# A change to a kernel

A Trainium2 kernel in Tile. Each change is traced through the code before it is run; then its result is given, and at the end why.

## The inputs

From the reference program:

~~~python
D_MODEL = 1024
BATCH = 1
SEQ = 256
DEPTH = 1
CTX_LEN = 256
GRID_W = 64
EPS = 1e-6
ATT_HEADS = 8
ATT_KV_HEADS = 2
ATT_GROUP = ATT_HEADS // ATT_KV_HEADS
HEAD_DIM = 64
WINDOW = 128
ATT_BLOCK = 128
ROPE_BASE = 10000.0
AXIS_ROT = HEAD_DIM // 2
GLA_HEADS = 4
GLA_DK = 64
GLA_DV = 128
GLA_RANK = 16
GLA_TAU = 16.0
GLA_CHUNK = 64
N_EXPERTS = 32
TOP_K = 4
D_FF = D_MODEL
SWIGLU_ALPHA = 1.702
SWIGLU_LIMIT = 7.0
MOE_BLOCK = 256
ATT_W = ATT_HEADS * HEAD_DIM
ATT_KV_W = ATT_KV_HEADS * HEAD_DIM
GLA_K_W = GLA_HEADS * GLA_DK
GLA_V_W = GLA_HEADS * GLA_DV
IN_SPLITS = (ATT_W, ATT_KV_W, ATT_KV_W, GLA_K_W, GLA_K_W, GLA_V_W, GLA_V_W, GLA_RANK, GLA_RANK, D_MODEL, D_MODEL)
C_IN = sum(IN_SPLITS)
kernel_name = 'hybrid_swa_gla_moe_dit_layer'
_drawn_inputs = setup_inputs
def setup_inputs(seed: int = 0) -> dict:
    key = jax.random.key(seed)
    ks = jax.random.split(key, 26)
    D = D_MODEL
    def nrm(k, shape, scale):
        return jax.random.normal(k, shape, jnp.float32) * scale
    return {
        'x': nrm(ks[0], (BATCH, SEQ, D), 1.0),
        'c': nrm(ks[1], (BATCH, D), 1.0),
        'ctx': nrm(ks[2], (BATCH, CTX_LEN, D), 1.0),
        'c_ctx': nrm(ks[3], (D,), 1.0),
        'w_mod': nrm(ks[4], (DEPTH, D, 6 * D), 0.5 * D ** -0.5),
        'b_mod': nrm(ks[5], (DEPTH, 6 * D), 0.02),
        'norm1': 1.0 + nrm(ks[6], (DEPTH, D), 0.02),
        'norm2': 1.0 + nrm(ks[7], (DEPTH, D), 0.02),
        'w_in': nrm(ks[8], (DEPTH, D, C_IN), D ** -0.5),
        'q_norm': 1.0 + nrm(ks[9], (DEPTH, HEAD_DIM), 0.02),
        'k_norm': 1.0 + nrm(ks[10], (DEPTH, HEAD_DIM), 0.02),
        'attn_sink': nrm(ks[11], (DEPTH, ATT_HEADS), 0.5),
        'w_alpha_f': nrm(ks[12], (DEPTH, GLA_RANK, GLA_K_W), GLA_RANK ** -0.5),
        'b_alpha_f': nrm(ks[13], (DEPTH, GLA_K_W), 0.1),
        'w_alpha_b': nrm(ks[14], (DEPTH, GLA_RANK, GLA_K_W), GLA_RANK ** -0.5),
        'b_alpha_b': nrm(ks[15], (DEPTH, GLA_K_W), 0.1),
        'gla_norm': 1.0 + nrm(ks[16], (DEPTH, GLA_DV), 0.02),
        'w_branch_attn': nrm(ks[17], (DEPTH, ATT_W, D), ATT_W ** -0.5),
        'w_branch_gla': nrm(ks[18], (DEPTH, GLA_V_W, D), GLA_V_W ** -0.5),
        'w_out': nrm(ks[19], (DEPTH, D, D), D ** -0.5),
        'w_router': nrm(ks[20], (DEPTH, D, N_EXPERTS), D ** -0.5),
        'b_router': nrm(ks[21], (DEPTH, N_EXPERTS), 0.01),
        'w_exp_in': nrm(ks[22], (DEPTH, N_EXPERTS, D, 2 * D_FF), D ** -0.5),
        'b_exp_in': nrm(ks[23], (DEPTH, N_EXPERTS, 2 * D_FF), 0.02),
        'w_exp_out': nrm(ks[24], (DEPTH, N_EXPERTS, D_FF, D), D_FF ** -0.5),
        'b_exp_out': nrm(ks[25], (DEPTH, N_EXPERTS, D), 0.02),
    }
def setup_inputs(seed=0):
    import zlib
    import numpy as np
    out = dict(_drawn_inputs(seed))
    spreads = {}
    factors = {'norm1': 5.628,
     'norm2': 14.253,
     'q_norm': 8.0,
     'k_norm': 8.0,
     'attn_sink': 8.0,
     'w_alpha_f': 3.387,
     'b_alpha_f': 7.138,
     'w_alpha_b': 2.835,
     'b_alpha_b': 6.562,
     'gla_norm': 8.0,
     'b_router': 50.217,
     'b_exp_in': 31.187,
     'b_exp_out': 64.0}
    for name, (base, spread) in spreads.items():
        noise = np.random.default_rng([zlib.crc32(name.encode()), seed]).standard_normal(out[name].shape)
        drawn = base * np.exp(spread * noise) if base else spread * noise
        out[name] = jnp.asarray(drawn.astype(out[name].dtype))
    for name, factor in factors.items():
        out[name] = (out[name] * factor).astype(out[name].dtype)
    return out
~~~

## The kernel

This version passes the check below. Parts that the changes do not touch are left out, as marked.

~~~python
import numpy as np
import concourse.bass as bass
import concourse.tile as tile
from concourse import mybir
from concourse.bass import ds
F32 = mybir.dt.float32
F32R = mybir.dt.float32r
BF16 = mybir.dt.bfloat16
U8 = mybir.dt.uint8
U32 = mybir.dt.uint32
I32 = mybir.dt.int32
AF = mybir.ActivationFunctionType
ALU = mybir.AluOpType
AX = mybir.AxisListType
PSUM = bass.MemoryType.PSUM
DRAM = bass.MemoryType.DRAM
P = 128
D = 1024
KB = D // P
NE = 32
CAP = 64
EPS = 1e-6
LV = (64, 32, 16, 8, 4, 2, 1)
NLV = len(LV)
NLC = 2 * NLV + 1
def _shape_constants():
# ... lines 27 to 36 left out
    iot = np.tile(np.arange(32, dtype=f), (P, 1))
    slot = np.tile(np.arange(1, CAP + 1, dtype=f), (P, 1))
# ... lines 39 to 44 left out
    qf, kf, qb, kb = [], [], [], []
# ... lines 46 to 57 left out
    oth = [tt > ii, tt < ii, np.ones((P, P), bool)]
# ... lines 59 to 62 left out
def layer(tc, t, dbg=None):
# ... lines 64 to 67 left out
    def dump(name, ap):
        if dbg and name in dbg:
            sp.dma_start(dbg[name], ap)
    cst = es.enter_context(tc.tile_pool(name="cst", bufs=1))
    dram = es.enter_context(tc.tile_pool(name="dram", bufs=1, space=DRAM))
    wp = es.enter_context(tc.tile_pool(name="wp", bufs=2))
    NRAW = 4
    split_pool = [None]
    def raw_load(src, name):
        r = wp.tile(list(src.shape), F32, tag="raw", name=name, bufs=NRAW)
        sp.dma_start(r, src)
        return r
    def split(r, name, lo_eng=None):
        h = split_pool[0].tile(list(r.shape), F32R, tag="wh", name=name + "h")
        l = split_pool[0].tile(list(r.shape), F32R, tag="wl", name=name + "l")
        act.activation(h, r, AF.Copy)
        (lo_eng or dve).tensor_sub(l, r, h.bitcast(F32))
        return h, l
    def kchunks(w, c0, n, name):
        out = []
        for q in range(w.shape[0] // 512):
            out.append(raw_load(w[q * 512:(q + 1) * 512, c0:c0 + n].rearrange("(k p) n -> p k n", p=P), f"{name}{q}"))
        return out
    cf = cst.tile([P, 544], F32, name="cf")
    cb = cst.tile([P, 640], BF16, name="cb")
# ... lines 93 to 98 left out
    ones = cst.tile([P, P], F32, name="ones")
    dve.memset(ones, 1.0)
    half = cst.tile([P, 32], F32, name="half")
    dve.memset(half, -0.5)
    def rstd(out, ss, n, tmp):
        dve.tensor_scalar(tmp, ss, 1.0 / n, EPS, op0=ALU.mult, op1=ALU.add)
        pool.tensor_tensor(out, tmp, half[:, 0:out.shape[1]], op=ALU.pow)
    mid, sub = ExitStack(), ExitStack()
    bx = mid.enter_context(tc.tile_pool(name="bx", bufs=1))
    split_pool[0] = mid.enter_context(tc.tile_pool(name="spl", bufs=2))
    mx = sub.enter_context(tc.tile_pool(name="mx", bufs=1, side="right"))
    v2n = [0]
    def v2(shape, name, dt=F32):
        v2n[0] += 1
        return mx.tile(shape, dt, tag="v2", name=f"{name}_{v2n[0]}", bufs=8)
    pj = mid.enter_context(tc.tile_pool(name="pj", bufs=4, space=PSUM))
    ms = mid.enter_context(tc.tile_pool(name="ms", bufs=4, space=PSUM))
    def bank(pool_=None, tag="ms", name="b"):
        return (pool_ or ms).tile([P, 512], F32, tag=tag, name=name)
    sm = mx.tile([P, P], F32, name="sm")
# ... lines 119 to 122 left out
    off, at = {}, 0
# ... lines 124 to 128 left out
    for i in range(4):
        src = t["x"][0] if i < 2 else t["ctx"][0]
        xi = mx.tile([P, D], F32, tag="u4", name=f"xin{i}", bufs=2)
        act.dma_start(xi, src[(i % 2) * P:(i % 2 + 1) * P])
        xt.append(xi)
    cbs = mx.tile([P, 640], F32, tag="sq", name="cbs")
# ... lines 135 to 140 left out
    smT = mx.tile([P, at], F32, name="smT")
    dve.tensor_copy(smT, smp[:, 0:at])
    cs = mx.tile([P, 16], F32, name="cs")
# ... lines 144 to 146 left out
    c4 = mx.tile([P, KB, 4], F32R, name="c4")
# ... lines 148 to 150 left out
    ss = mx.tile([P, 4], F32, name="ss")
    rx = mx.tile([P, 4], F32, name="rx")
    tx = mx.tile([P, 4], F32, name="tx")
    xnT = bx.tile([P, KB, 512], F32, tag="t1", name="xnT")
    for i in range(4):
        sq = mx.tile([P, D], F32, tag="sq", name=f"sq{i}")
# ... lines 157 to 178 left out
    m4 = bx.tile([4, 2 * D], F32, tag="acc", name="m4")
# ... lines 180 to 182 left out
    s4 = mx.tile([4, 2], F32, name="s4")
    act.dma_start(s4, t["s4"])
    mtp = bank(name="mtp")
    for n in range(16):
        pe.matmul(mtp[:, 2 * n:2 * n + 2], m4[:, n * P:(n + 1) * P], s4, start=True, stop=True)
    md = mx.tile([P, 16, 2], F32, name="md")
    ob = off["bm"]
    dve.tensor_tensor(md, mtp[:, 0:32].rearrange("p (n s) -> p n s", s=2),
                      smT[:, ob:ob + 16].unsqueeze(2).to_broadcast([P, 16, 2]), op=ALU.add)
    on = off["n1"]
    dve.scalar_tensor_tensor(md[:, 8:16], md[:, 8:16], 1.0,
                             smT[:, on:on + 8].unsqueeze(2).to_broadcast([P, 8, 2]), op0=ALU.add, op1=ALU.mult)
    hh = bx.tile([P, KB, 512], F32R, tag="hh", name="hh")
    hl = bx.tile([P, KB, 512], F32R, tag="hl", name="hl")
    win = t["w_in"][0]
    for k in range(KB):
        hk = v2([P, 512], "hk")
        for s in range(2):
            dve.tensor_scalar(hk[:, s * 256:(s + 1) * 256], xnT[:, k, s * 256:(s + 1) * 256],
                              md[:, 8 + k, s:s + 1], md[:, k, s:s + 1], op0=ALU.mult, op1=ALU.add)
        act.activation(hh[:, k], hk, AF.Copy)
        dve.tensor_sub(hl[:, k], hk, hh[:, k].bitcast(F32))
    mrow = dram.tile([1, 4 * D], F32, name="mrow")
    bml = t["b_mod"]
    def late_mod(half_):
        name = f"ml{half_}"
        acc = bx.tile([P, 2 * D], F32, tag="acc", name=name)
        c0 = 2 * D * (1 + half_)
        for k in range(KB):
            r = raw_load(wmod[k * P:(k + 1) * P, c0:c0 + 2 * D], f"{name}{k}")
            if k == 0:
                act.activation(acc, r, AF.Copy, scale=csv[:, k, 0:1])
            else:
                act.activation(r, r, AF.Copy, scale=csv[:, k, 0:1])
                pool.tensor_add(acc, acc, r)
            yield
        brow = raw_load(bml[:, c0:c0 + 2 * D], name + "b")
        for n in range(4):
            b = bank(pj, "pj", f"{name}p{n}")
            pe.matmul(b[0:1], ones[:, 0:1], acc[:, n * 512:(n + 1) * 512], start=True, stop=True)
            dve.tensor_add(brow[:, n * 512:(n + 1) * 512], b[0:1], brow[:, n * 512:(n + 1) * 512])
        act.dma_start(mrow[:, c0 - 2 * D:c0], brow)
        yield
    from itertools import chain
    late = chain(late_mod(0), late_mod(1))
    def late_step(n=1):
        for _ in range(n):
            next(late, None)
    def proj(c0, n, tiles, ctx_n, name, evac):
        ch = kchunks(win, c0, n, name)
        bs = [bank(pj, "pj", f"{name}_{i}") for i in tiles]
        for q, r in enumerate(ch):
            for kk in range(4):
                k = 4 * q + kk
                if kk % 2 == 0:
                    h, l = split(r[:, kk:kk + 2], f"{name}{k}")
                for a, w, last in ((hh, h, False), (hh, l, False), (hl, h, True)):
                    for i, b in zip(tiles, bs):
                        m = n if i < 2 else ctx_n
                        pe.matmul(b[:, 0:m], a[:, k, i * P:(i + 1) * P], w[:, kk % 2, 0:m],
                                  start=k == 0 and a is hh and w is h, stop=k == KB - 1 and last)
        for i, b in zip(tiles, bs):
            evac(i, b)
    gk = mx.tile([P, 4, 256], F32, tag="gk", name="gk")
    gv = mx.tile([P, 4, 512], F32, name="gv")
    gq = mx.tile([P, 2, 256], F32, tag="gq", name="gq")
    akv = mx.tile([P, 4, 256], F32, name="akv")
    aq = mx.tile([P, 2, 512], F32, tag="u4", name="aq", bufs=2)
    sgr = mx.tile([P, 2, 512], F32, tag="sq", name="sgr")
    def silu(i, c0, src):
        d = sgr[:, i, c0:c0 + 256]
        act.activation(d, src, AF.Tanh, scale=0.5)
        dve.scalar_tensor_tensor(d, d, 1.0, src, op0=ALU.add, op1=ALU.mult)
    def ev1(i, b):
        act.activation(gk[:, i], b[:, 0:256], AF.Copy)
        dve.tensor_copy(gv[:, i, 0:256], b[:, 256:512])
    def ev2(i, b):
        dve.tensor_copy(gv[:, i, 256:512], b[:, 0:256])
        if i < 2:
            silu(i, 0, b[:, 256:512])
    def ev3(i, b):
        dve.tensor_copy(akv[:, i], b[:, 0:256])
        if i < 2:
            act.activation(gq[:, i], b[:, 256:512], AF.Copy)
    def ev4(i, b):
        act.activation(aq[:, i], b, AF.Copy)
    def ev5(i, b):
        silu(i, 256, b[:, 0:256])
    wlr = mx.tile([P, KB, 32], F32, name="wlr")
    act.dma_start(wlr, win[:, 2304:2336].rearrange("(k p) n -> p k n", p=P))
    wlh = mx.tile([P, 2, KB, 32], F32R, name="wlh")
    pool.tensor_copy(wlh[:, 0], wlr)
    pool.tensor_sub(wlh[:, 1], wlr, wlh[:, 0].bitcast(F32))
    wal = mx.tile([33, 512], F32, name="wal")
    dve.memset(wal, 0.0)
# ... lines 278 to 280 left out
    act.dma_start(wal[32:33, 256:512], t["b_alpha_b"])
    proj(1024, 512, (0, 1, 2, 3), 512, "pa", ev1)
    lrp = bank(name="lrp")
    for k in range(KB):
        for x, (w, a) in enumerate(((0, hh), (0, hl), (1, hh))):
            pe.matmul(lrp[0:32], wlh[:, w, k], a[:, k], start=k == 0 and x == 0, stop=k == KB - 1 and x == 2)
    lrT = mx.tile([33, 512], F32, name="lrT")
    dve.memset(lrT[32:33], 1.0)
    act.activation(lrT[0:32], lrp[0:32], AF.Copy)
    clr = bx.tile([P, 33 * P], F32R, tag="lsg", name="clr")
    cls = [raw_load(t["cl"][:, a:min(a + 2048, 33 * P)], f"cl{a}") for a in range(0, 33 * P, 2048)]
    for j, r in enumerate(cls):
        act.activation(clr[:, j * 2048:j * 2048 + r.shape[1]], r, AF.Copy)
    cmk = mx.tile([P, NLV, P], U8, name="cmk")
    cms = raw_load(t["cm"], "cms")
    pool.tensor_copy(cmk, cms.rearrange("p (l n) -> p l n", l=NLV))
    las = bx.tile([P, 2, 4, 512], F32R, tag="t1", name="las")
    for i in range(4):
        zp = bank(name=f"zp{i}")
        pe.matmul(zp, lrT[:, i * P:(i + 1) * P], wal, start=True, stop=True)
        za = v2([P, 512], "za")
        dve.tensor_scalar(za, zp, -1.0, None, op0=ALU.mult)
        dve.tensor_tensor(za, za, zp, op=ALU.min)
        act.activation(za, za, AF.Exp)
        act.activation(za, za, AF.Ln, bias=1.0)
        dve.scalar_tensor_tensor(za, zp, 0.0, za, op0=ALU.min, op1=ALU.subtract)
        act.activation(las[:, 0, i], za, AF.Copy)
        dve.tensor_sub(las[:, 1, i], za, las[:, 0, i].bitcast(F32))
    proj(1536, 512, (0, 1, 2, 3), 256, "pc", ev2)
    late_step(2)
    proj(512, 512, (0, 1, 2, 3), 256, "pb", ev3)
    late_step(2)
    proj(0, 512, (0, 1), 0, "pe", ev4)
    late_step(2)
    lc = lambda d, j, n=1: clr[:, (d * NLC + j) * P:(d * NLC + j + n) * P]
    oth = lambda j: clr[:, (2 * NLC + j) * P:(2 * NLC + j + 1) * P]
    st = {}
    for d in range(2):
        seqs = (2, 3) if d == 0 else (3, 2)
        sp_ = [bank(name=f"st{d}{f}") for f in range(2)]
        lat_i = 0 if d == 0 else 1
        ke = {}
        for i, later in ((seqs[0], seqs[1]), (seqs[1], None), (lat_i, None)):
            eb = bank(name=f"ke{d}{i}")
            mm = [(oth(d), i)] + ([(oth(2), later)] if later is not None else [])
            for x, (cm_, ti) in enumerate(mm):
                for hl_ in range(2):
                    pe.matmul(eb[:, 0:256], cm_, las[:, hl_, ti, d * 256:(d + 1) * 256],
                              start=x == 0 and hl_ == 0, stop=x == len(mm) - 1 and hl_ == 1)
            kf = v2([P, 256], "kf")
            act.activation(kf, eb[:, 0:256], AF.Exp)
            dve.tensor_mul(kf, kf, gk[:, i])
            ke[i] = kf
            for f in range(2):
                pe.matmul(sp_[f][:, 0:256] if i >= 2 else sp_[f][:, 256:512], kf[:, f * P:(f + 1) * P],
                          gv[:, i, f * 256:(f + 1) * 256], start=i == seqs[0] or i < 2, stop=i != seqs[0],
                          skip_group_check=True)
        for f in range(2):
            s = mx.tile([P, 2, 2, P], F32, name=f"S{d}{f}")
            pool.memset(s, 0.0)
            for hd in range(2):
                dve.tensor_copy(s[hd * 64:hd * 64 + 64, :, hd],
                                sp_[f][hd * 64:hd * 64 + 64].rearrange("p (a h n) -> p a h n", a=2, h=2)[:, :, hd])
            st[d, f] = s
    qk, A, qfs = {}, {}, {}
    for i in range(2):
        qkp = bank(name=f"qkp{i}")
        for f in range(2):
            pe.transpose(qkp[:, 2 * f * P:(2 * f + 1) * P], gq[:, i, f * P:(f + 1) * P], ident)
            pe.transpose(qkp[:, (2 * f + 1) * P:(2 * f + 2) * P], gk[:, i, f * P:(f + 1) * P], ident)
        qk[i] = mx.tile([P, 2, 2, P], F32, name=f"qkT{i}")
        qv = qkp.rearrange("p (f w n) -> p f w n", f=2, w=2)
        act.activation(qk[i][:, :, 0], qv[:, :, 0], AF.Copy, scale=0.125)
        dve.tensor_copy(qk[i][:, :, 1], qv[:, :, 1])
    proj(2048, 256, (0, 1), 0, "pd", ev5)
    late_step(1)
    gn = mx.tile([P, P], F32, name="gn")
    act.dma_start(gn, t["gla_norm"].to_broadcast([P, P]))
    dve.tensor_scalar(gn, gn, 0.5, None, op0=ALU.mult)
    dve.tensor_mul(sgr.rearrange("p i (h n) -> p (i h) n", h=4), sgr.rearrange("p i (h n) -> p (i h) n", h=4),
                   gn.unsqueeze(1).to_broadcast([P, 8, P]))
    brT = bx.tile([P, 4, 4, 256], F32R, tag="t1", name="brT")
    og = mx.tile([P, 2, 512], F32, tag="u4", name="og", bufs=2)
    gs = mx.tile([P, 2, 4], F32, name="gs")
    gr_ = mx.tile([P, 2, 4], F32, name="gr_")
    def to_branch(src, i, which):
        b = bank(name=f"tb{which}{i}")
        for k in range(4):
            pe.transpose(b[:, k * P:(k + 1) * P], src[:, k * P:(k + 1) * P], ident)
        bv = b.rearrange("p (k n) -> p k n", k=4)
        h = brT[:, 2 * which, :, i * P:(i + 1) * P]
        act.activation(h, bv, AF.Copy)
        dve.tensor_tensor(brT[:, 2 * which + 1, :, i * P:(i + 1) * P], bv, h.bitcast(F32), op=ALU.subtract)
    def gla_units():
        for i in range(2):
            A[i] = mx.tile([P, 2, 2, P], F32, name=f"A{i}")
            la = lambda d, hl_, f, i=i: las[:, hl_, i, d * 256 + f * P:d * 256 + (f + 1) * P]
            for g in range(4):
                n = 2 if g < 3 else 1
                Es = []
                for f in range(2):
                    qkf = qk[i][:, f]
                    eb = bank(name=f"e{i}{f}{g}")
                    for x in range(4):
                        pe.matmul(eb[:, 0:2 * n * P], la(x // 2, x % 2, f), lc(x // 2, 4 * g, 2 * n), start=x == 0, stop=x == 3)
                    if g == 3:
                        for x in range(4):
                            pe.matmul(eb[:, (2 + x // 2) * P:(3 + x // 2) * P], la(x // 2, x % 2, f), lc(x // 2, 14),
                                      start=x % 2 == 0, stop=x % 2 == 1)
                    E = v2([P, 2, 2, P], f"E{i}{f}{g}")
                    act.activation(E, eb.rearrange("p (l w n) -> p l w n", l=2, w=2), AF.Exp)
                    if g < 3:
                        dve.tensor_mul(E, E, qkf.unsqueeze(1).to_broadcast([P, 2, 2, P]))
                    else:
                        s = st[i, f]
                        col = E[:, 1, 0, P - 1:P] if i == 0 else E[:, 1, 1, 0:1]
                        dve.scalar_tensor_tensor(s[:, 1], s[:, 0], col, s[:, 1], op0=ALU.mult, op1=ALU.add)
                        qf = mx.tile([P, 2, P], F32, name=f"qf{i}{f}")
                        dve.tensor_mul(qf, E[:, 1], qkf[:, 0].unsqueeze(1).to_broadcast([P, 2, P]))
                        qfs[i, f] = qf
                        dve.tensor_mul(E[:, 0], E[:, 0], qkf)
                        dve.tensor_scalar(E[:, 1, 0], qkf[:, 0], 2.0, None, op0=ALU.mult)
                        dve.tensor_copy(E[:, 1, 1], qkf[:, 1])
                    Es.append(E)
                for hd in range(2):
                    lo = hd * 64
                    ab = bank(name=f"a{i}{g}{hd}")
                    for j in range(2):
                        for f in range(2):
                            pe.matmul(ab[:, (2 * j + f) * P:(2 * j + f + 1) * P], Es[f][lo:lo + 64, j, 1],
                                      Es[f][lo:lo + 64, j, 0], start=True, stop=True)
                    for j in range(2):
                        src = ab[:, j * 256:(j + 1) * 256].rearrange("p (f n) -> p f n", f=2)
                        if g + j == 0:
                            act.activation(A[i][:, hd], src, AF.Copy)
                        else:
                            dve.copy_predicated(A[i][:, hd], cmk[:, 2 * g + j - 1].unsqueeze(1).to_broadcast([P, 2, P]), src)
                yield
        for i in range(2):
            ob_ = bank(name=f"og{i}")
            for hd in range(4):
                f, h2_ = hd // 2, hd % 2
                o = ob_[:, hd * P:(hd + 1) * P]
                pe.matmul(o, A[i][:, h2_, f], gv[:, i, hd * P:(hd + 1) * P], start=True, stop=False)
                pe.matmul(o, qfs[i, f][:, 0], st[0, f][:, 0 if i == 0 else 1, h2_], start=False, stop=False)
                pe.matmul(o, qfs[i, f][:, 1], st[1, f][:, 1 if i == 0 else 0, h2_], start=False, stop=True)
            sq = v2([P, 512], f"gsq{i}")
            act.activation(sq, ob_, AF.Square)
            dve.tensor_reduce(gs[:, i], sq.rearrange("p (h n) -> p h n", h=4), axis=AX.X, op=ALU.add)
            dve.tensor_scalar(gs[:, i], gs[:, i], 1.0 / 128, EPS, op0=ALU.mult, op1=ALU.add)
            pool.tensor_tensor(gr_[:, i], gs[:, i], half[:, 0:4], op=ALU.pow)
            dve.tensor_tensor(og[:, i].rearrange("p (h n) -> p h n", h=4), ob_.rearrange("p (h n) -> p h n", h=4),
                              gr_[:, i].unsqueeze(2).to_broadcast([P, 4, P]), op=ALU.mult)
            dve.tensor_mul(og[:, i], og[:, i], sgr[:, i])
            to_branch(og[:, i], i, 1)
            yield
    qn = mx.tile([P, 2, 64], F32, name="qn")
    act.dma_start(qn[:, 0], t["q_norm"].to_broadcast([P, 64]))
    act.dma_start(qn[:, 1], t["k_norm"].to_broadcast([P, 64]))
    snk = mx.tile([P, 8], F32, name="snk")
    act.dma_start(snk, t["attn_sink"].to_broadcast([P, 8]))
    tab = mx.tile([P, 2, 2, 2, 64], F32, name="tab")
    for w in range(2):
        g = qn[:, w]
        gsw = qn[:, w].rearrange("p (a h n) -> p a h n", a=2, h=2)
        dve.tensor_mul(tab[:, w, 0], rc.rearrange("p (i n) -> p i n", i=2), g.unsqueeze(1).to_broadcast([P, 2, 64]))
        for h_ in range(2):
            for i in range(2):
# ... lines 449 to 451 left out
    def rope(dst, src, w, i, nh):
        c_, s_ = tab[:, w, 0, i], tab[:, w, 1, i]
        tmp = v2([P, nh, 64], "rt")
        sv = src.rearrange("p h (a f n) -> p h a f n", a=2, f=2)
        tv = tmp.rearrange("p h (a f n) -> p h a f n", a=2, f=2)
        sw = s_.rearrange("p (a f n) -> p a f n", a=2, f=2)
        for f in range(2):
            dve.tensor_tensor(tv[:, :, :, f], sv[:, :, :, 1 - f],
                              sw[:, :, f].unsqueeze(1).to_broadcast([P, nh, 2, 16]), op=ALU.mult)
        dve.tensor_mul(dst, src, c_.unsqueeze(1).to_broadcast([P, nh, 64]))
        dve.tensor_add(dst, dst, tmp)
    qs = mx.tile([P, 2, 8], F32, name="qs")
    ks = mx.tile([P, 4, 2], F32, name="ks")
    kr = v2([P, 4, 2, 64], "kr")
    qT = mx.tile([P, 4, 2, P], F32, tag="gk", name="qT")
    kT = mx.tile([P, 512], F32, tag="gq", name="kT")
    sq = v2([P, 4, 2, 64], "ksq")
    kv_ = akv[:, :, 0:128].rearrange("p i (h n) -> p i h n", h=2)
    dve.tensor_mul(sq, kv_, kv_)
    dve.tensor_reduce(ks, sq, axis=AX.X, op=ALU.add)
    dve.tensor_scalar(ks, ks, 1.0 / 64, EPS, op0=ALU.mult, op1=ALU.add)
    pool.tensor_tensor(ks.rearrange("p a b -> p (a b)"), ks.rearrange("p a b -> p (a b)"), half[:, 0:8], op=ALU.pow)
    dve.tensor_mul(kr, kv_, ks.unsqueeze(3).to_broadcast([P, 4, 2, 64]))
    kp = bank(name="kp")
    for i in range(4):
        kd = mx.tile([P, 2, 64], F32, tag="kd", name=f"kd{i}", bufs=2)
        if i < 2:
            rope(kd, kr[:, i], 1, i, 2)
        else:
            dve.tensor_mul(kd, kr[:, i], qn[:, 1].unsqueeze(1).to_broadcast([P, 2, 64]))
        pe.transpose(kp[:, i * P:(i + 1) * P], kd.rearrange("p h n -> p (h n)"), ident)
    act.activation(kT, kp, AF.Copy)
    for i in range(2):
        sq = v2([P, 512], f"qsq{i}")
        dve.tensor_mul(sq, aq[:, i], aq[:, i])
        dve.tensor_reduce(qs[:, i], sq.rearrange("p (h n) -> p h n", h=8), axis=AX.X, op=ALU.add)
        dve.tensor_scalar(qs[:, i], qs[:, i], 1.0 / 64, EPS, op0=ALU.mult, op1=ALU.add)
        pool.tensor_tensor(qs[:, i], qs[:, i], half[:, 0:8], op=ALU.pow)
        qr = v2([P, 4, 2, 64], f"qr{i}")
        dve.tensor_tensor(qr.rearrange("p g v n -> p v g n"), aq[:, i].rearrange("p (v g n) -> p v g n", v=2, g=4),
                          qs[:, i].rearrange("p (v g) -> p v g", v=2).unsqueeze(3).to_broadcast([P, 2, 4, 64]), op=ALU.mult)
        qd = v2([P, 8, 64], f"qd{i}")
        rope(qd, qr.rearrange("p g v n -> p (g v) n"), 0, i, 8)
        qp = bank(name=f"qp{i}")
        for g in range(4):
            pe.transpose(qp[:, g * P:(g + 1) * P], qd.rearrange("p h n -> p (h n)")[:, g * P:(g + 1) * P], ident)
        act.activation(qT[:, :, i], qp.rearrange("p (g n) -> p g n", g=4), AF.Copy)
    ao = mx.tile([P, 2, 512], F32, tag="u4", name="ao", bufs=2)
    nsk = mx.tile([P, 8], F32, name="nsk")
    snp = mx.tile([P, 8], F32, name="snp")
    dve.tensor_copy(snp.rearrange("p (g v) -> p v g", v=2), snk.rearrange("p (v g) -> p v g", v=2))
    dve.tensor_scalar(nsk, snp, -1.0, None, op0=ALU.mult)
    def attn_units():
        for i in range(2):
            oc = slice(P, 2 * P) if i == 0 else slice(0, P)
            for g in range(4):
                nm = f"{i}{g}"
                st4 = mx.tile([P, 4, 2], F32, tag="st4", name=f"st4{nm}", bufs=3)
                nmx, den, esk = st4[:, 0], st4[:, 1], st4[:, 2]
                sb = [bank(name=f"s{nm}{v}") for v in range(2)]
                for v in range(2):
                    pe.matmul(sb[v], qT[v * 64:v * 64 + 64, g, i], kT[v * 64:v * 64 + 64], start=True, stop=False,
                              skip_group_check=True)
                for v in range(2):
                    pe.matmul(sb[v][:, oc], identb, far_a if i == 0 else far_b, start=False, stop=True, skip_group_check=True)
                for v in range(2):
                    dve.tensor_reduce(nmx[:, v:v + 1], sb[v], axis=AX.X, op=ALU.max, negate=True)
                dve.scalar_tensor_tensor(nmx, nmx, 0.125, nsk[:, 2 * g:2 * g + 2], op0=ALU.mult, op1=ALU.min)
                dve.tensor_add(esk, nmx, snp[:, 2 * g:2 * g + 2])
                Pm = []
                for v in range(2):
                    p_ = v2([P, 512], f"Pm{nm}{v}")
                    act.activation(p_, sb[v], AF.Exp, bias=nmx[:, v:v + 1], scale=0.125, accum_out=den[:, v:v + 1])
                    Pm.append(p_)
                act.activation(esk, esk, AF.Exp)
                dve.tensor_add(den, den, esk)
                dve.reciprocal(den, den)
                PTs = []
                for v in range(2):
                    pb = bank(name=f"pt{nm}{v}")
                    for b4 in range(4):
                        pe.transpose(pb[:, b4 * P:(b4 + 1) * P], Pm[v][:, b4 * P:(b4 + 1) * P], ident)
                    PT = v2([P, 4, P], f"PT{nm}{v}")
                    pv = pb.rearrange("p (b n) -> p b n", b=4)
                    (act.activation(PT, pv, AF.Copy) if v else dve.tensor_copy(PT, pv))
                    PTs.append(PT)
                ob_ = bank(name=f"o{nm}")
                for v in range(2):
                    for b4 in range(4):
                        pe.matmul(ob_[:, v * 64:(v + 1) * 64], PTs[v][:, b4], akv[:, b4, P + v * 64:P + (v + 1) * 64],
                                  start=b4 == 0, stop=b4 == 3)
                dve.tensor_tensor(ao[:, i].rearrange("p (v g n) -> p g v n", v=2, g=4)[:, g],
                                  ob_[:, 0:P].rearrange("p (v n) -> p v n", v=2),
                                  den.unsqueeze(2).to_broadcast([P, 2, 64]), op=ALU.mult)
                yield
            to_branch(ao[:, i], i, 0)
    ga_, at_ = gla_units(), attn_units()
    done = [False, False]
    while not all(done):
        for j, (u, n) in enumerate(((ga_, 1), (at_, 1))):
            for _ in range(n):
                if not done[j] and next(u, u) is u:
                    done[j] = True
    sg = bx.tile([P, 2, 2 * D], F32, tag="lsg", name="sg")
    for n in range(4):
        def ev(i, b, n=n):
            act.activation(sg[:, i, n * 512:(n + 1) * 512], b, AF.Tanh, scale=0.5)
        proj(2336 + n * 512, 512, (0, 1), 0, f"pg{n}", ev)
        late_step(2)
    late_step(20)
    dump("og", og.rearrange("p i n -> p (i n)"))
    dump("ao", ao.rearrange("p i n -> p (i n)"))
    sub.close()
    keep = es.enter_context(tc.tile_pool(name="keep", bufs=1, side="right"))
    xn = keep.tile([P, 2, D], F32, name="xn")
    tl = ExitStack()
    mx = tl.enter_context(tc.tile_pool(name="tl", bufs=1, side="right"))
    def mm3(bs, ah, al, ks_, r, first, last, name):
        for kk, k in enumerate(ks_):
            if kk % 2 == 0:
                h, l = split(r[:, kk:kk + 2], f"{name}{k}")
            for a, ww, x in ((ah, h, 0), (ah, l, 1), (al, h, 2)):
                for i, b in enumerate(bs):
                    pe.matmul(b, a[:, k, i * P:(i + 1) * P], ww[:, kk % 2], start=first and kk == 0 and x == 0,
                              stop=last and kk == len(ks_) - 1 and x == 2)
    yb = mx.tile([P, 2, D], F32, name="yb")
    for n in range(2):
        for which, w in ((0, t["w_branch_attn"][0]), (1, t["w_branch_gla"][0])):
            r = kchunks(w, n * 512, 512, f"wb{n}{which}")
            bs = [bank(pj, "pj", f"br{n}{which}{i}") for i in range(2)]
            mm3(bs, brT[:, 2 * which], brT[:, 2 * which + 1], range(4), r[0], True, True, f"wb{n}{which}")
            for i in range(2):
                g = sg[:, i, which * D + n * 512:which * D + (n + 1) * 512]
                dst = yb[:, i, n * 512:(n + 1) * 512]
                if which == 0:
                    dve.scalar_tensor_tensor(dst, g, 1.0, bs[i], op0=ALU.add, op1=ALU.mult)
                else:
                    dve.scalar_tensor_tensor(g, g, 1.0, bs[i], op0=ALU.add, op1=ALU.mult)
                    dve.tensor_add(dst, dst, g)
    yh = bx.tile([P, KB, 256], F32R, tag="hh", name="yh")
    yl = bx.tile([P, KB, 256], F32R, tag="hl", name="yl")
# ... lines 593 to 604 left out
    gt = mx.tile([P, 3, D], F32, name="gt")
    act.dma_start(gt, mrow[:, 0:3 * D].rearrange("o (a n) -> o a n", a=3).to_broadcast([P, 3, D]))
    for i in range(2):
        act.dma_start(xn[:, i], t["x"][0][i * P:(i + 1) * P])
    for n in range(2):
# ... lines 610 to 613 left out
        for i in range(2):
            sl = slice(n * 512, (n + 1) * 512)
            tmp = mx.tile([P, 512], F32, tag="xt", name=f"xt{n}{i}", bufs=2)
# ... lines 617 to 619 left out
    h2h = keep.tile([P, 2, D], F32R, name="h2h")
    h2l = keep.tile([P, 2, D], F32R, name="h2l")
    wr = mx.tile([P, KB, NE], F32, name="wr")
    act.dma_start(wr, t["w_router"][0].rearrange("(k p) n -> p k n", p=P))
    br = mx.tile([P, NE], F32, name="br")
    act.dma_start(br, t["b_router"].to_broadcast([P, NE]))
    n2 = mx.tile([P, D], F32, name="n2")
    act.dma_start(n2, t["norm2"].to_broadcast([P, D]))
    dve.scalar_tensor_tensor(n2, gt[:, 2], 1.0, n2, op0=ALU.add, op1=ALU.mult)
    wd = keep.tile([P, 2, NE], F32, name="wd")
    selb = mx.tile([P, 2, NE], BF16, name="selb")
    sel = mx.tile([P, 2, NE], F32, name="sel")
    s2 = mx.tile([P, 2], F32, name="s2")
    r2 = mx.tile([P, 2], F32, name="r2")
    t2 = mx.tile([P, 2], F32, name="t2")
    for i in range(2):
        h2 = mx.tile([P, D], F32, tag="h2", name=f"h2{i}", bufs=2)
# ... lines 637 to 643 left out
        hT = mx.tile([P, KB, P], F32, tag="hT", name=f"hT{i}", bufs=2)
        for g in range(2):
# ... lines 646 to 649 left out
            bv = b.rearrange("p (k n) -> p k n", k=4)
            (act.activation(dst, bv, AF.Copy) if g else dve.tensor_copy(dst, bv))
        for k in range(KB):
            pe.matmul(lp[:, 0:NE], hT[:, k], wr[:, k], start=k == 0, stop=k == KB - 1)
        lg = mx.tile([P, NE], F32, tag="lg", name=f"lg{i}", bufs=2)
        dve.tensor_add(lg, lp[:, 0:NE], br)
        m8 = mx.tile([P, 8], F32, tag="m8", name=f"m8{i}", bufs=2)
        i8 = mx.tile([P, 8], U32, tag="i8", name=f"i8{i}", bufs=2)
        if8 = mx.tile([P, 8], F32, tag="if8", name=f"if8{i}", bufs=2)
# ... lines 659 to 661 left out
        ng = mx.tile([P, 1], F32, tag="ng", name=f"ng{i}", bufs=2)
        dve.tensor_scalar(ng, m8[:, 0:1], -1.0, None, op0=ALU.mult)
        e4 = mx.tile([P, 4], F32, tag="e4", name=f"e4{i}", bufs=2)
        dn = mx.tile([P, 1], F32, tag="dn", name=f"dn{i}", bufs=2)
        act.activation(e4, m8[:, 0:4], AF.Exp, bias=ng, accum_out=dn)
        dve.reciprocal(dn, dn)
        dve.tensor_scalar(e4, e4, dn, None, op0=ALU.mult)
        eq = mx.tile([P, 4, NE], F32, tag="eq", name=f"eq{i}", bufs=2)
        dve.tensor_tensor(eq, iot.unsqueeze(1).to_broadcast([P, 4, NE]), if8[:, 0:4].unsqueeze(2).to_broadcast([P, 4, NE]),
                          op=ALU.is_equal)
        dve.tensor_reduce(sel[:, i], eq.rearrange("p k e -> p e k"), axis=AX.X, op=ALU.add)
        dve.tensor_copy(selb[:, i], sel[:, i])
        dve.tensor_mul(eq, eq, e4.unsqueeze(2).to_broadcast([P, 4, NE]))
        dve.tensor_reduce(wd[:, i], eq.rearrange("p k e -> p e k"), axis=AX.X, op=ALU.add)
    pos = keep.tile([P, 2, NE], F32, name="pos")
    pp = bank(name="pp")
# ... lines 678 to 683 left out
    cnt = keep.tile([P, 1], F32, name="cnt")
    dve.tensor_reduce(cnt, pp[:, 2 * NE:3 * NE], axis=AX.X, op=ALU.max)
    cnti = keep.tile([P, 1], I32, name="cnti")
    dve.tensor_copy(cnti, cnt)
    wdr = keep.tile([P, 2, NE, 2], F32R, name="wdr")
    dve.tensor_copy(wdr[:, :, :, 0], wd)
    dve.tensor_sub(wdr[:, :, :, 1], wd, wdr[:, :, :, 0].bitcast(F32))
    wdT = keep.tile([NE, 2, P], F32, name="wdT")
# ... lines 692 to 703 left out
    mp = mo.enter_context(tc.tile_pool(name="mp", bufs=1))
    split_pool[0] = mo.enter_context(tc.tile_pool(name="spl2", bufs=2))
    yp = mo.enter_context(tc.tile_pool(name="yp", bufs=1, space=PSUM))
    gp = mo.enter_context(tc.tile_pool(name="gp", bufs=2, space=PSUM))
    mi = mo.enter_context(tc.tile_pool(name="mi", bufs=2, space=PSUM))
    b2 = mp.tile([NE, D], F32, name="b2")
    act.dma_start(b2, t["b_exp_out"][0])
    b1T = keep.tile([P, NE, 16], F32, name="b1T")
    b1r = t["b_exp_in"][0].rearrange("e (b p) -> (e b) p", p=P)
    b1p = bank(mi, "mi", "b1p")
    for j in range(4):
        bt = mp.tile([P, P], F32, tag="b1", name=f"b1{j}", bufs=2)
# ... lines 716 to 718 left out
    identr = mp.tile([P, P], F32R, name="identr")
    act.activation(identr, ident, AF.Copy)
    gt2 = keep.tile([P, D], F32, name="gt2")
# ... lines 722 to 727 left out
    GC = (0, D, 512, D + 512)
    GS = 4
    def group_hot(g):
        G = mp.tile([P, 2, GS, 2, CAP], F32R, tag="G", name=f"G{g}", bufs=2)
        for hf in range(2):
            dve.tensor_tensor(G[:, :, :, hf], slot1.unsqueeze(1).unsqueeze(1).to_broadcast([P, 2, GS, CAP]),
                              pos[:, :, g * GS:(g + 1) * GS].unsqueeze(3).to_broadcast([P, 2, GS, CAP]), op=ALU.is_equal)
        xs = mp.tile([P, GS, KB, 2 * CAP], F32R, tag="xs", name=f"xs{g}", bufs=2)
        return G, xs
    def gather(G, xs, k):
        b = bank(mi, "mi", "ga")
        for hf, src in enumerate((h2h, h2l)):
            for i in range(2):
                pe.matmul(b[:, hf * 256:(hf + 1) * 256], src[:, i, k * P:(k + 1) * P], G[:, i, :, 0],
                          start=i == 0, stop=i == 1)
        dst = xs[:, :, k].rearrange("p e (h s) -> p h e s", h=2)
        bv = b.rearrange("p (h e s) -> p h e s", h=2, e=GS)
        (act.activation(dst, bv, AF.Copy) if k % 2 else dve.tensor_copy(dst, bv))
    class Ex:
        pass
    def start(e, G):
# ... lines 749 to 756 left out
        x.st = mp.tile([P, 256], F32R, tag="st", name=f"st{e}", bufs=3)
        act.activation(x.st, b[:, 0:256], AF.Copy)
        x.w = mp.tile([P, 1], F32, tag="ws", name=f"ws{e}", bufs=3)
        dve.tensor_reduce(x.w, b[:, 256:258], axis=AX.X, op=ALU.add)
        x.a = mp.tile([P, KB, 2 * CAP], F32R, tag="a", name=f"a{e}", bufs=2)
        return x
    def load1(e, g):
        return kchunks(w1[e], GC[g], 512, f"w1_{e}_{g}_")
    def load2(e, n):
        return kchunks(w2[e], n * 512, 512, f"w2_{e}_{n}_")
    def big(chunks, lhs, name):
        b = bank(gp, "gu", name)
        for q, r in enumerate(chunks):
            h, l = split(r, f"{name}_{q}")
            for kk in range(4):
                k = 4 * q + kk
                pe.matmul(b, lhs[:, k], h[:, kk], start=k == 0, stop=False)
                pe.matmul(b, lhs[:, k], l[:, kk], start=False, stop=k == KB - 1)
        return b
    def layer1(x, xs, g, ch):
        b = big(ch, xs[:, x.e % GS], f"g{x.e}_{g}")
        gu = mp.tile([P, 512], F32, tag="gu", name=f"gu{x.e}_{g}", bufs=3)
        act.activation(gu, b, AF.Copy)
        return gu
    def fold(x, g, gu):
        b = mi.tile([P, 256], F32, tag="mi", name=f"t{x.e}_{g}")
# ... lines 783 to 785 left out
        o = mp.tile([P, 4, CAP], F32, tag="o1", name=f"o{x.e}_{g}", bufs=3)
        dve.tensor_tensor(o, b.rearrange("p (b s) -> p b s", b=4),
                          b1T[:, x.e, up * 8 + hf * 4:up * 8 + hf * 4 + 4].unsqueeze(2).to_broadcast([P, 4, CAP]), op=ALU.add)
        if not up:
            dve.tensor_scalar(o, o, 7.0, None, op0=ALU.min)
            sg_ = mp.tile([P, 4, CAP], F32, tag="sg", name=f"sg{x.e}_{g}", bufs=2)
# ... lines 792 to 800 left out
    def layer2(x, n, ch):
        b = big(ch, x.a, f"d{x.e}_{n}")
        oh = mp.tile([P, 512], F32R, tag="oh", name=f"oh{x.e}_{n}", bufs=2)
        ol = mp.tile([P, 512], F32R, tag="ol", name=f"ol{x.e}_{n}", bufs=2)
        act.activation(oh, b, AF.Copy, scale=x.w)
        dve.scalar_tensor_tensor(ol, b, x.w, oh.bitcast(F32), op0=ALU.mult, op1=ALU.subtract)
        return oh, ol
    def scatter(x, n, o):
        for i in range(2):
            for q in range(2):
                pe.matmul(ys[i][n], x.st[:, i * P:(i + 1) * P], o[q], start=False,
                          stop=x.e == NE - 1 and q == 1, skip_group_check=True)
# ... lines 813 to 852 left out
    for i in range(2):
        for n in range(2):
            sl = slice(n * 512, (n + 1) * 512)
            tmp = mp.tile([P, 512], F32, tag="gu", name=f"f{i}{n}", bufs=3)
# ... lines 857 to 861 left out
    with tc.If(most > CAP):
        fb = ExitStack()
        fp = fb.enter_context(tc.tile_pool(name="fp", bufs=1))
        fq = fb.enter_context(tc.tile_pool(name="fq", bufs=2, space=PSUM))
        wm = fp.tile([P, 2, NE], F32, name="wm")
        dve.scalar_tensor_tensor(wm, pos, float(CAP), wd, op0=ALU.is_gt, op1=ALU.mult)
        hT = fp.tile([P, KB, 2 * P], F32, name="fhT")
        for i in range(2):
            h2 = fp.tile([P, D], F32, tag="fh2", name=f"fh2{i}")
            dve.tensor_add(h2, h2h[:, i].bitcast(F32), h2l[:, i].bitcast(F32))
            for k in range(KB):
                b = fq.tile([P, 512], F32, tag="fb", name=f"fb{i}{k}")
                pe.transpose(b[:, 0:P], h2[:, k * P:(k + 1) * P], ident)
                dve.tensor_copy(hT[:, k, i * P:(i + 1) * P], b[:, 0:P])
        yf = fp.tile([P, 2, D], F32, name="yf")
        dve.memset(yf, 0.0)
        with tc.For_i(0, NE, 1) as e:
            be = fp.tile([P, 16], F32, name="be")
            dve.tensor_copy(be, b1T[:, ds(e, 1)].rearrange("p o b -> p (o b)"))
            we = fp.tile([P, 2], F32, name="we")
            dve.tensor_copy(we, wm[:, :, ds(e, 1)].rearrange("p i o -> p (i o)"))
            aT = fp.tile([P, KB, 2 * P], F32, name="faT")
            for hf in range(2):
                ws = []
                for g in range(2):
                    for q in range(2):
                        w = fp.tile([P, 4, 512], F32, tag=f"fw{g}{q}", name=f"fw{g}{q}")
# ... lines 889 to 892 left out
                for b4 in range(4):
                    bs = [fq.tile([P, 512], F32, tag="fb", name=f"fg{g}") for g in range(2)]
# ... lines 895 to 899 left out
                    gt_ = fp.tile([P, 256], F32, tag="fgt", name="fgt")
                    up_ = fp.tile([P, 256], F32, tag="fup", name="fup")
                    sg_ = fp.tile([P, 256], F32, tag="fsg", name="fsg")
# ... lines 903 to 908 left out
            for n in range(2):
                ws = []
                for q in range(2):
                    w = fp.tile([P, 4, 512], F32, tag=f"fw0{q}", name=f"fv{q}")
# ... lines 913 to 915 left out
                for i in range(2):
                    b = fq.tile([P, 512], F32, tag="fb", name="fo")
# ... lines 918 to 927 left out
_INS = ['x', 'c', 'ctx', 'c_ctx', 'w_mod', 'b_mod', 'norm1', 'norm2', 'w_in', 'q_norm', 'k_norm', 'attn_sink',
        'w_alpha_f', 'b_alpha_f', 'w_alpha_b', 'b_alpha_b', 'gla_norm', 'w_branch_attn', 'w_branch_gla', 'w_out',
        'w_router', 'b_router', 'w_exp_in', 'b_exp_in', 'w_exp_out', 'b_exp_out']
def _consts():
    c = _shape_constants()
    c["s4"] = np.tile(np.eye(2, dtype=np.float32), (2, 1))
    return c
def kernel(**inputs):
# ... lines 936 to 943 left out
    for name, a in arrays.items():
        t[name[3:]] = nc.dram_tensor(name, a.shape, mybir.dt.from_np(a.dtype), kind="ExternalInput").ap()
    t["out"] = nc.dram_tensor("out_x", (1, 256, D), F32, kind="ExternalOutput").ap()
# ... lines 947 to 951 left out
~~~

## The check

Each version is built for the chip and then run in the instruction-level simulator with its race detector on. The run must end, and the outputs must be finite and agree with the reference within bounds. A version can fail by a data race, a semaphore race, a deadlock, NaN or inf, wrong values, a read of memory that it has not written, or a refusal by the build. The simulator fills memory that was never written with NaN and refuses most reads of bytes that still belong to an earlier tile. Tile gives a tile its slot at its first write; tiles of one tag take their slots in the order in which the code first writes them, while other ready work may be reordered; a deadlock over slots is found when the kernel is built.

## Change 1, to the kernel above

~~~diff
--- before.py
+++ after.py
@@ -306,42 +306,13 @@
         dve.scalar_tensor_tensor(za, zp, 0.0, za, op0=ALU.min, op1=ALU.subtract)
         act.activation(las[:, 0, i], za, AF.Copy)
         dve.tensor_sub(las[:, 1, i], za, las[:, 0, i].bitcast(F32))
-    proj(1536, 512, (0, 1, 2, 3), 256, "pc", ev2)
-    late_step(2)
     proj(512, 512, (0, 1, 2, 3), 256, "pb", ev3)
     late_step(2)
     proj(0, 512, (0, 1), 0, "pe", ev4)
     late_step(2)
     lc = lambda d, j, n=1: clr[:, (d * NLC + j) * P:(d * NLC + j + n) * P]
     oth = lambda j: clr[:, (2 * NLC + j) * P:(2 * NLC + j + 1) * P]
-    st = {}
-    for d in range(2):
-        seqs = (2, 3) if d == 0 else (3, 2)
-        sp_ = [bank(name=f"st{d}{f}") for f in range(2)]
-        lat_i = 0 if d == 0 else 1
-        ke = {}
-        for i, later in ((seqs[0], seqs[1]), (seqs[1], None), (lat_i, None)):
-            eb = bank(name=f"ke{d}{i}")
-            mm = [(oth(d), i)] + ([(oth(2), later)] if later is not None else [])
-            for x, (cm_, ti) in enumerate(mm):
-                for hl_ in range(2):
-                    pe.matmul(eb[:, 0:256], cm_, las[:, hl_, ti, d * 256:(d + 1) * 256],
-                              start=x == 0 and hl_ == 0, stop=x == len(mm) - 1 and hl_ == 1)
-            kf = v2([P, 256], "kf")
-            act.activation(kf, eb[:, 0:256], AF.Exp)
-            dve.tensor_mul(kf, kf, gk[:, i])
-            ke[i] = kf
-            for f in range(2):
-                pe.matmul(sp_[f][:, 0:256] if i >= 2 else sp_[f][:, 256:512], kf[:, f * P:(f + 1) * P],
-                          gv[:, i, f * 256:(f + 1) * 256], start=i == seqs[0] or i < 2, stop=i != seqs[0],
-                          skip_group_check=True)
-        for f in range(2):
-            s = mx.tile([P, 2, 2, P], F32, name=f"S{d}{f}")
-            pool.memset(s, 0.0)
-            for hd in range(2):
-                dve.tensor_copy(s[hd * 64:hd * 64 + 64, :, hd],
-                                sp_[f][hd * 64:hd * 64 + 64].rearrange("p (a h n) -> p a h n", a=2, h=2)[:, :, hd])
-            st[d, f] = s
+    dec = mx.tile([P, 4], F32, name="dec")
     qk, A, qfs = {}, {}, {}
     for i in range(2):
         qkp = bank(name=f"qkp{i}")
@@ -352,13 +323,6 @@
         qv = qkp.rearrange("p (f w n) -> p f w n", f=2, w=2)
         act.activation(qk[i][:, :, 0], qv[:, :, 0], AF.Copy, scale=0.125)
         dve.tensor_copy(qk[i][:, :, 1], qv[:, :, 1])
-    proj(2048, 256, (0, 1), 0, "pd", ev5)
-    late_step(1)
-    gn = mx.tile([P, P], F32, name="gn")
-    act.dma_start(gn, t["gla_norm"].to_broadcast([P, P]))
-    dve.tensor_scalar(gn, gn, 0.5, None, op0=ALU.mult)
-    dve.tensor_mul(sgr.rearrange("p i (h n) -> p (i h) n", h=4), sgr.rearrange("p i (h n) -> p (i h) n", h=4),
-                   gn.unsqueeze(1).to_broadcast([P, 8, P]))
     brT = bx.tile([P, 4, 4, 256], F32R, tag="t1", name="brT")
     og = mx.tile([P, 2, 512], F32, tag="u4", name="og", bufs=2)
     gs = mx.tile([P, 2, 4], F32, name="gs")
@@ -392,9 +356,8 @@
                     if g < 3:
                         dve.tensor_mul(E, E, qkf.unsqueeze(1).to_broadcast([P, 2, 2, P]))
                     else:
-                        s = st[i, f]
-                        col = E[:, 1, 0, P - 1:P] if i == 0 else E[:, 1, 1, 0:1]
-                        dve.scalar_tensor_tensor(s[:, 1], s[:, 0], col, s[:, 1], op0=ALU.mult, op1=ALU.add)
+                        dve.tensor_copy(dec[:, 2 * i + f:2 * i + f + 1],
+                                        E[:, 1, 0, P - 1:P] if i == 0 else E[:, 1, 1, 0:1])
                         qf = mx.tile([P, 2, P], F32, name=f"qf{i}{f}")
                         dve.tensor_mul(qf, E[:, 1], qkf[:, 0].unsqueeze(1).to_broadcast([P, 2, P]))
                         qfs[i, f] = qf
@@ -416,6 +379,7 @@
                         else:
                             dve.copy_predicated(A[i][:, hd], cmk[:, 2 * g + j - 1].unsqueeze(1).to_broadcast([P, 2, P]), src)
                 yield
+    def out_units():
         for i in range(2):
             ob_ = bank(name=f"og{i}")
             for hd in range(4):
@@ -463,7 +427,7 @@
     qs = mx.tile([P, 2, 8], F32, name="qs")
     ks = mx.tile([P, 4, 2], F32, name="ks")
     kr = v2([P, 4, 2, 64], "kr")
-    qT = mx.tile([P, 4, 2, P], F32, tag="gk", name="qT")
+    qT = mx.tile([P, 4, 2, P], F32, name="qT")
     kT = mx.tile([P, 512], F32, tag="gq", name="kT")
     sq = v2([P, 4, 2, 64], "ksq")
     kv_ = akv[:, :, 0:128].rearrange("p i (h n) -> p i h n", h=2)
@@ -544,14 +508,51 @@
                                   ob_[:, 0:P].rearrange("p (v n) -> p v n", v=2),
                                   den.unsqueeze(2).to_broadcast([P, 2, 64]), op=ALU.mult)
                 yield
-            to_branch(ao[:, i], i, 0)
     ga_, at_ = gla_units(), attn_units()
-    done = [False, False]
-    while not all(done):
-        for j, (u, n) in enumerate(((ga_, 1), (at_, 1))):
-            for _ in range(n):
-                if not done[j] and next(u, u) is u:
-                    done[j] = True
+    for u in "EEFEEFEEFEEFFFFFF":
+        next(ga_ if u == "E" else at_, None)
+    proj(1536, 512, (0, 1, 2, 3), 256, "pc", ev2)
+    late_step(2)
+    proj(2048, 256, (0, 1), 0, "pd", ev5)
+    late_step(1)
+    gn = mx.tile([P, P], F32, name="gn")
+    act.dma_start(gn, t["gla_norm"].to_broadcast([P, P]))
+    dve.tensor_scalar(gn, gn, 0.5, None, op0=ALU.mult)
+    dve.tensor_mul(sgr.rearrange("p i (h n) -> p (i h) n", h=4), sgr.rearrange("p i (h n) -> p (i h) n", h=4),
+                   gn.unsqueeze(1).to_broadcast([P, 8, P]))
+    st = {}
+    for d in range(2):
+        seqs = (2, 3) if d == 0 else (3, 2)
+        sp_ = [bank(name=f"st{d}{f}") for f in range(2)]
+        lat_i = 0 if d == 0 else 1
+        ke = {}
+        for i, later in ((seqs[0], seqs[1]), (seqs[1], None), (lat_i, None)):
+            eb = bank(name=f"ke{d}{i}")
+            mm = [(oth(d), i)] + ([(oth(2), later)] if later is not None else [])
+            for x, (cm_, ti) in enumerate(mm):
+                for hl_ in range(2):
+                    pe.matmul(eb[:, 0:256], cm_, las[:, hl_, ti, d * 256:(d + 1) * 256],
+                              start=x == 0 and hl_ == 0, stop=x == len(mm) - 1 and hl_ == 1)
+            kf = v2([P, 256], "kf")
+            act.activation(kf, eb[:, 0:256], AF.Exp)
+            dve.tensor_mul(kf, kf, gk[:, i])
+            ke[i] = kf
+            for f in range(2):
+                pe.matmul(sp_[f][:, 0:256] if i >= 2 else sp_[f][:, 256:512], kf[:, f * P:(f + 1) * P],
+                          gv[:, i, f * 256:(f + 1) * 256], start=i == seqs[0] or i < 2, stop=i != seqs[0],
+                          skip_group_check=True)
+        for f in range(2):
+            s = v2([P, 2, 2, P], f"S{d}{f}")
+            pool.memset(s, 0.0)
+            for hd in range(2):
+                dve.tensor_copy(s[hd * 64:hd * 64 + 64, :, hd],
+                                sp_[f][hd * 64:hd * 64 + 64].rearrange("p (a h n) -> p a h n", a=2, h=2)[:, :, hd])
+            dve.scalar_tensor_tensor(s[:, 1], s[:, 0], dec[:, 2 * d + f:2 * d + f + 1], s[:, 1], op0=ALU.mult, op1=ALU.add)
+            st[d, f] = s
+    for i in range(2):
+        to_branch(ao[:, i], i, 0)
+    for _ in out_units():
+        pass
     sg = bx.tile([P, 2, 2 * D], F32, tag="lsg", name="sg")
     for n in range(4):
         def ev(i, b, n=n):
~~~

### Trace

1. The hunks, in order.
   - Hunk 1 removes `proj(1536,...,"pc",ev2)` with its `late_step(2)`, and the `st` block. It adds `dec` [P,4] F32 in `mx`.
   - Hunk 2 removes `proj(2048,...,"pd",ev5)`, its `late_step(1)`, and the `gn`/`sgr` scaling.
   - Hunk 3: at g == 3 the update of `s[:, 1]` becomes a `tensor_copy` of one column of `E` into `dec`.
   - Hunk 4 starts a second generator, `out_units`, at the output half of `gla_units`.
   - Hunk 5: `qT` leaves tag "gk" for a slot of its own.
   - Hunk 6 drops `to_branch(ao...)` from `attn_units`, runs the units by a string, then places pc, pd, gn, the `st` block (S tiles now from `v2`), `to_branch` for both i, and `out_units`.

2. Does the string drive both generators to their ends? "EEFEEFEEFEEFFFFFF" has 8 E and 9 F.
   - `gla_units` yields at the end of each (i, g), 2*4 = 8 times. The first `next` does i=0 g=0, the fourth i=0 g=3, the eighth i=1 g=3 with its `copy_predicated` calls, which stand before that yield. Nothing follows the eighth yield.
   - `attn_units` also yields 8 times; the ninth `next` only ends it. All of `A`, `qfs`, `dec` and `ao` is issued.

3. Does each moved read have its writer first?
   - `gv[:, i, 0:256]` is written in `ev1` (pa, unmoved) and `gv[:, i, 256:512]` in `ev2` (pc). Their readers are the `st` matmuls and `out_units`, both after pc. `gla_units` up to its last yield reads no `gv`.
   - `gq` and `akv` come from `ev3` in pb, and `aq` from `ev4` in pe; both stay ahead of the transposes and of attention.
   - `sgr[:, i, 0:256]` comes from `ev2` and 256:512 from `ev5`. The `gn` multiply follows both, and `out_units` reads `sgr` after it.
   - `st` and `A` are names of `layer` captured by closure. `st = {}` is filled before `for _ in out_units()` runs any body, and `gla_units` no longer names `st`.

4. Is the decay the same number?
   - Before, with s = st[i, f], the column was `E[:, 1, 0, P - 1:P]` for i = 0 and `E[:, 1, 1, 0:1]` for i = 1. Now column 2*i+f holds it: 0 and 1 for i=0, 2 and 3 for i=1. The reader takes `dec[:, 2 * d + f:2 * d + f + 1]` for `st[d, f]`, so d stands where i stood.
   - Could the copy see `E[:, 1]` after it is replaced? The copy is issued before `dve.tensor_scalar(E[:, 1, 0], ...)` and `dve.tensor_copy(E[:, 1, 1], ...)`, and Tile tracks these accesses of one tile. The copy therefore reads the exponential.
   - All four columns are written by the eighth E step, before the `st` block. Only written columns are read, so no NaN fill is reached.

5. Are the new operands legal? The copy is SBUF to SBUF, [P,1] F32 both sides. The scalar in `scalar_tensor_tensor` is a [P,1] F32 pointer in SBUF, as the VectorE page of the Trainium skill allows. Both tensor inputs, `s[:, 0]` and `s[:, 1]`, start at partition 0, so the hang over inputs in different quadrants does not arise. On the same engine, the half-partition `tensor_copy` calls write `s` just before it; that read-after-write needs a wait, because the skill's VectorE page says the drain alone does not make it safe. Tile emits the wait from the tracked access of `s`.

6. Tag "gk": `gk` is now read late, by `dve.tensor_mul(kf, kf, gk[:, i])`, after attention. Would `qT` overwrite it, or wait for ever on its release? `qT` was on that tag and is now on its own, so neither happens. Tag "gq": `kT` still takes `gq`'s slot, and `gq`'s last read is the `qkp` transposes, which remain before `kT`'s `act.activation(kT, kp, AF.Copy)`. Nothing late reads `gq`.

7. Tag "t1", one slot: `las`, then `brT`. The `st` block still reads `las` after attention. Does `brT` get written before that? Its first write is now in `for i in range(2): to_branch(ao[:, i], i, 0)`, after the `st` block, and the attention units no longer call it. Every `las` reader precedes it in code, so the release depends on nothing that waits for `brT`. Tag "lsg" likewise: `clr` is last read by `oth` in the `st` block, and `sg` is first written later by pg.

8. Tag "u4", two slots: xin0 to xin3, `aq`, `ao`, `og`. `ao` is first written in the first F; `og` in `out_units`. With `aq` in one slot and `ao` in the other, `og` needs `aq`'s, whose last read is building `qr` for i = 1, long before. Both `ao` and `og` then live together in two slots. Tag "sq": `sgr` follows sq3, whose last access is earlier.

9. Tag "v2", eight slots of 2048 bytes. S is 2*2*128*4 = 2048 bytes, so it fits. In code order the first writes are three kf, S00, S01, three kf, S10, S11, gsq0, gsq1.
   - The kf tiles end with their two matmuls, so the peak need is four S plus one or two others. No kf waits for an S to be freed.
   - `S` must survive until the `og` matmuls; its release comes only after its last accessor. The earlier E, Pm and PT tiles have all their readers before the block; none is held across.
   - Half of each S is left unwritten by the half-partition copies; `pool.memset(s, 0.0)` covers it, so a recycled slot shows no old bytes.

10. PSUM. The "ms" tag has four banks. Per d the `st` block holds `sp_[0]`, `sp_[1]` and one or two `eb`; no unit leaves a bank open at its yield. The `sp_` flags are unchanged: the start at i < 2 clears bits over the bank, but the ctx sum in 0:256 is already complete, and by the skill's PSUM page a clear touches bits, not data. `sp_` is read before `to_branch` asks for its banks. "pj" gets pc's four and pd's two, each drained by its evac.

11. The late generator: `late_step` calls before pg are 2, 2, 2, 1, the same seven as before, with the closing `late_step(20)` unchanged. Part of `late_mod`'s setting is left out, but its calls in total do not change. Each proj draws two "raw" slots of four and each late step one, released by their reads.

12. Space in `mx`: four S of 2048 bytes leave (8192), `qT` adds 4096 and `dec` 16 before padding. The total falls, so no refusal over space.

13. The ranking holds no fault met on any schedule. The riskiest new access is the late read of `gk` and `las` in the `st` block. It is closed by `qT = mx.tile([P, 4, 2, P], F32, name="qT")` and by `to_branch(ao[:, i], i, 0)` standing after that block. The decay is closed by `dec` being copied before `E[:, 1]` is overwritten. The forecast is that the version passes.

Verdict before the run: it passes the check (chance of passing: 94 in 100).

### Result

The version passed the check.

## Why change 1 passed

A near version deadlocked:

~~~text
DeadlockException: Deadlock detected!
Tile qT_884 (needed by I-932, InstActivation from kernel.py::462) is waiting for a slot of tag 'gk' of pool 'mx' (bufs=1); all of that tag's slots are held by gk_402.
Tile sg_1933 (needed by I-2004, InstActivation from kernel.py::559) is waiting for a slot of tag 'lsg' of pool 'bx' (bufs=1); all of that tag's slots are held by clr_575.
Tile pg2_0_2109 (needed by I-2115, InstMatmult from kernel.py::242) is waiting for a slot of tag 'pj' of pool 'pj' (bufs=4); all of that tag's slots are held by pg0_0_1938, pg0_1_1939, pg1_0_2029, pg1_1_2030.
[cut]
~~~

From that version to this one:

~~~diff
--- before.py
+++ after.py
@@ -428,5 +428,5 @@
     ks = mx.tile([P, 4, 2], F32, name="ks")
     kr = v2([P, 4, 2, 64], "kr")
-    qT = mx.tile([P, 4, 2, P], F32, tag="gk", name="qT")
+    qT = mx.tile([P, 4, 2, P], F32, name="qT")
     kT = mx.tile([P, 512], F32, tag="gq", name="kT")
     sq = v2([P, 4, 2, 64], "ksq")
@@ -543,5 +543,5 @@
                           skip_group_check=True)
         for f in range(2):
-            s = mx.tile([P, 2, 2, P], F32, name=f"S{d}{f}")
+            s = v2([P, 2, 2, P], f"S{d}{f}")
             pool.memset(s, 0.0)
             for hd in range(2):
~~~

The change moves the `st` block behind attention, so `dve.tensor_mul(kf, kf, gk[:, i])` now reads `gk` after every use of `qT`. The easiest break was therefore the slot `gk` used to hand to `qT`. The line `qT = mx.tile([P, 4, 2, P], F32, name="qT")` gives `qT` a slot of its own.

In the near version `qT` still carried `tag="gk"`. Its message says that `qT_884` (I-932, an InstActivation) waits for a slot of tag 'gk' with bufs=1, held by `gk_402`. That slot frees only after the late multiplies. The rest of the cycle is likely this: those multiplies write `kf` tiles of tag "v2", which come in code order after attention's `Pm` and `PT` tiles, and `Pm` needs scores made from `qT`.

The waits of `sg_1933` for `clr_575` and of `pg2_0_2109` for pj banks are likely consequences. `clr` is read by `oth` in the same stuck block, and the pg evacuations write `sg`.

The rule is in the message and the check: a one-slot tag passes on only after its holder's last access, and tiles of one tag are first written in code order. In the original kernel the `st` block stood ahead of `qT`, which protected the shared tag.

On a chip. No chip run of this version is shown, and a pass in the simulator leaves that open.

The trace in hindsight. The forecast was right. Step 6 decided it: it asks whether `qT` would wait for ever on `gk`'s release, and closes that with the slot of its own, the point the near version's deadlock confirms.

Recounted: 8 E and 9 F against 8 yields each; S at 2*2*128*4 = 2048 bytes; `qT` at 4*2*128*4 = 4096; seven late steps before pg.

The pass settles for the checker the doubts about `las` before `brT`, `clr` before `sg`, the eight "v2" slots and the space. Step 11 touches left-out setting of `late_mod` but rests on call counts that are printed.

To carry over. When a block of reads moves later, check every one-slot tag whose old holder it reads: if the moved block waits for the next tile of that tag, by data or by the code order in which tiles of some tag are first written, that tile needs a slot of its own or a first write behind the block, or the build finds a cycle.
